# A change to a kernel

A Trainium2 kernel in Tile. Each change is traced through the code before it is run; then its result is given, and at the end why.

## The inputs

From the reference program:

~~~python
D_MODEL = 1024
BATCH = 1
SEQ = 1024
DEPTH = 2
N_MIXERS = 2
RMS_EPS = 1e-6
ROPE_THETA = 10000.0
Q_BLOCK = 128
MAX_POS_OFFSET = 4096
DA_HEADS = 8
DA_QK_DIM = 64
DA_V_DIM = 2 * DA_QK_DIM
DA_WIDTH = DA_HEADS * DA_V_DIM
MLA_HEADS = 8
MLA_Q_LORA = 384
MLA_KV_LORA = 256
MLA_NOPE = 128
MLA_ROPE = 64
MLA_V = 128
MLA_WIDTH = MLA_HEADS * MLA_V
MLA_IN = MLA_Q_LORA + MLA_KV_LORA + MLA_ROPE + MLA_WIDTH
kernel_name = "hybrid_diffattn_mla_adaln_encoder"
_drawn_inputs = setup_inputs
def setup_inputs(seed: int = 0) -> dict:
    key = jax.random.key(seed)
    ks = jax.random.split(key, 24)
    f32 = jnp.float32
    nrm = lambda k, shape, fan_in: jax.random.normal(k, shape, f32) * (fan_in ** -0.5)
    gain = lambda k, n: 1.0 + 0.02 * jax.random.normal(k, (n,), f32)
    D = D_MODEL
    x = jax.random.normal(ks[0], (BATCH, SEQ, D), f32)
    c = jax.random.normal(ks[1], (BATCH, D), f32)
    offs = jax.random.randint(ks[2], (BATCH, 1), 0, MAX_POS_OFFSET, dtype=jnp.int32)
    positions = offs + jnp.arange(SEQ, dtype=jnp.int32)[None, :]
    return {
        "x": x,
        "c": c,
        "positions": positions,
        "ada_w0": nrm(ks[3], (D, 3 * D), D),
        "ada_b0": 0.02 * jax.random.normal(ks[4], (3 * D,), f32),
        "norm_g0": gain(ks[5], D),
        "w_in0": nrm(ks[6], (D, 4 * DA_WIDTH), D),
        "lam_q1": 0.1 * jax.random.normal(ks[7], (DA_QK_DIM,), f32),
        "lam_k1": 0.1 * jax.random.normal(ks[8], (DA_QK_DIM,), f32),
        "lam_q2": 0.1 * jax.random.normal(ks[9], (DA_QK_DIM,), f32),
        "lam_k2": 0.1 * jax.random.normal(ks[10], (DA_QK_DIM,), f32),
        "subln_g": gain(ks[11], DA_V_DIM),
        "w_out0": nrm(ks[12], (DA_WIDTH, D), DA_WIDTH),
        "ada_w1": nrm(ks[13], (D, 3 * D), D),
        "ada_b1": 0.02 * jax.random.normal(ks[14], (3 * D,), f32),
        "norm_g1": gain(ks[15], D),
        "w_in1": nrm(ks[16], (D, MLA_IN), D),
        "q_a_norm_g": gain(ks[17], MLA_Q_LORA),
        "w_q_b": nrm(ks[18], (MLA_Q_LORA, MLA_HEADS * (MLA_NOPE + MLA_ROPE)), MLA_Q_LORA),
        "kv_a_norm_g": gain(ks[19], MLA_KV_LORA),
        "w_kv_b": nrm(ks[20], (MLA_KV_LORA, MLA_HEADS * (MLA_NOPE + MLA_V)), MLA_KV_LORA),
        "w_out1": nrm(ks[21], (MLA_WIDTH, D), MLA_WIDTH),
        "final_norm_g": gain(ks[22], D),
    }
def setup_inputs(seed=0):
    import zlib
    import numpy as np
    out = dict(_drawn_inputs(seed))
    spreads = {}
    factors = {'ada_b0': 2.765,
     'norm_g0': 6.017,
     'lam_q1': 200.0,
     'lam_k1': 64.0,
     'lam_q2': 8.0,
     'lam_k2': 8.0,
     'subln_g': 6.983,
     'ada_b1': 4.924,
     'norm_g1': 8.0,
     'q_a_norm_g': 8.0,
     'kv_a_norm_g': 8.0,
     'final_norm_g': 19.962}
    for name, (base, spread) in spreads.items():
        noise = np.random.default_rng([zlib.crc32(name.encode()), seed]).standard_normal(out[name].shape)
        drawn = base * np.exp(spread * noise) if base else spread * noise
        out[name] = __import__('jax').numpy.asarray(drawn.astype(out[name].dtype))
    for name, factor in factors.items():
        out[name] = (out[name] * factor).astype(out[name].dtype)
    return out
~~~

## The kernel

This version passes the check below. Parts that the changes do not touch are left out, as marked.

~~~python
import math
from contextlib import ExitStack, nullcontext
import numpy as np
import concourse.bass as bass
import concourse.tile as tile
from concourse import mybir
from concourse._compat import with_exitstack
from concourse.masks import make_identity
F32 = mybir.dt.float32
F32R = mybir.dt.float32r
I32 = mybir.dt.int32
BF16 = mybir.dt.bfloat16
AF = mybir.ActivationFunctionType
ALU = mybir.AluOpType
AX = mybir.AxisListType
PSUM = bass.MemoryType.PSUM
DRAM = bass.MemoryType.DRAM
P = 128
D = 1024
T = 1024
NT = T // P
KT = D // P
HF = 512
NH = 8
QL = 384
KVL = 256
EPS = 1e-6
_W = [("norm_g0", KT), ("ada_bsh0", KT), ("ada_bsc0", KT), ("norm_g1", KT), ("ada_bsh1", KT),
      ("ada_bsc1", KT), ("subln_g", 1), ("q_a_norm_g", 3), ("kv_a_norm_g", 2), ("inv", 1), ("ada_bg0", KT), ("ada_bg1", KT)]
VEC, NVEC = {}, 0
for _n, _c in _W:
    VEC[_n] = (NVEC, _c)
    NVEC += _c
DEF = 7
ROT = 3
DEF1 = 0
FILL0 = ((1, 2, 1, 1, 1, 0), (1, 1, 1, 1, 1, 1)) * 3 + ((1, 2, 1, 1, 1, 0), (1, 1, 1, 1, 1, 0))
FILL1 = ((1, 0, 1, 0), (0, 1, 0, 0)) * 4
SPL1 = 2
Z_PRE = 16
V_LATE = 6
# ... lines 42 to 54 stand in the diff
WV1 = 3
ADA_B = 4
X1_AT = 6
HL_V = (0, 1)
SKEW1 = 3
X_ACT0 = (0, 2)
X_CUT = 256
WARM = (8, 9)
SIN_AT = (4, 5, 7)
FIN_LAG = 1
SKEW = 1
PADL = 96 // 4
PADR = 96 // 4
GUARD = 2.0 ** 40
FMAX = 3.4028e38
LAM0 = 0.8 - 0.6 * math.exp(-0.3 * 0)
SC0 = 64 ** -0.5
SC1 = 192 ** -0.5
def f32v(ap):
    return ap.bitcast(F32)
@with_exitstack
def trunk(ctx: ExitStack, tc: tile.TileContext, A, out):
    nc = tc.nc
    SP, PE, V, S, G = nc.sync, nc.tensor, nc.vector, nc.scalar, nc.gpsimd
    def pool(stack, name, bufs=1, side="left", space=None):
        kw = dict(name=name, bufs=bufs, reuse_waits="tile")
        if space is not None:
            kw["space"] = space
            if space == DRAM:
                kw.pop("reuse_waits")
        else:
            kw["side"] = side
        return stack.enter_context(tc.tile_pool(**kw))
    const = pool(ctx, "const")
    sm = pool(ctx, "sm", bufs=4)
    padl = pool(ctx, "padl")
    padl.tile([P, PADL], F32, name="padl")
    pst = ExitStack()
    ps = None
    NB = {}
    psa = pool(ctx, "psacc", bufs=1, space=PSUM)
    turn = 0
    def psum(name, **tags):
        nonlocal ps, turn
        pst.close()
        NB.clear()
        NB.update(tags)
        turn = 0
        ps = pool(pst, name, bufs=1, space=PSUM)
    def bank(tag, name, shape=None):
        nonlocal turn
        if tag == "acc":
            turn += 1
            if (turn - 1) % (2 + NB.get("accx", 0)) < 2:
                return psa.tile([P, HF], F32, name=name, tag="acc", bufs=2)
            tag = "accx"
        return ps.tile(shape or [P, HF], F32, name=name, tag=tag, bufs=NB[tag])
    dr = pool(ctx, "dr", bufs=1, space=DRAM)
    padr = pool(ctx, "padr", side="right")
    padr.tile([P, PADR], F32, name="padr")
    wst = pool(ctx, "wst", side="right")
    vS = [[dr.tile([4, 2, P, 2, 4, P], F32, name=f"vS{l}_{f}") for f in range(2)] for l in range(2)]
    oS = dr.tile([NH, 2, 2, P, HF], F32, name="oS")
    oF = dr.tile([NH, 2, P, HF], F32, name="oF")
    tS = dr.tile([7, 4, P, HF], F32, name="tS")
    sS = dr.tile([4, 2, P, HF], F32, name="sS")
    x1S = dr.tile([NT, P, D], F32, name="x1S")
    zS = dr.tile([NH, 2, P, HF], F32, name="zS")
    gateS = [dr.tile([D], F32, name=f"gateS{l}") for l in range(2)]
    ident = const.tile([P, P], F32, name="ident")
    make_identity(nc, ident)
    ones = const.tile([P, P], F32, name="ones")
    V.memset(ones, 1.0)
    cosT = const.tile([P, T], F32, name="cosT")
# ... lines 129 to 135 left out
    for l in range(2):
        a_ = const.tile([P, KT], F32, name=f"moda{l}")
        b_ = const.tile([P, KT], F32, name=f"modb{l}")
        mods.append((part(f"norm_g{l}"), part(f"ada_bsh{l}"), part(f"ada_bsc{l}"), a_, b_))
    g8 = const.tile([P, 1], F32, name="g8")
    V.tensor_scalar(g8, part("subln_g"), 0.5 * (1.0 - LAM0) * math.sqrt(P) / GUARD, None, op0=ALU.mult)
# ... lines 142 to 149 left out
    def rsqrt8k(w):
        y, u = sm.tile([P, 1], F32, name="rq_y"), sm.tile([P, 1], F32, name="rq_t")
        V.tensor_scalar(y.bitcast(I32), w.bitcast(I32), -0.5, float(0x5F3759DF), op0=ALU.mult, op1=ALU.add)
        for c in (3.0, 12.0, 768.0):
            V.tensor_scalar(u, w, y[:, 0:1], y[:, 0:1], op0=ALU.mult, op1=ALU.mult)
            V.scalar_tensor_tensor(out=y, in0=u, scalar=-c, in1=y, op0=ALU.add, op1=ALU.mult)
# ... lines 156 to 167 left out
    def fetch_strip(srcs, nks):
        raws = []
        for src, nk in zip(srcs, nks):
            raw = wst.tile([P, HF], F32, name="wraw", tag="wraw", bufs=2)
            fetch_strip.last = SP.dma_start(raw[:, : nk * P], src).ins
            raws.append((raw, nk))
# ... lines 174 to 181 left out
    def split_raw(raw, nk, wp=None, pair_of=None):
# ... lines 183 to 194 left out
        for k in range(nk):
            hi.append(h_[:, k * P : (k + 1) * P])
            lo.append(l_[:, k * P : (k + 1) * P])
        load_strip.last = cp.ins
        return hi, lo
    def strip_half(w, rhs, half):
        hi, lo = w
        acc = bank("acc", "acc")
# ... lines 203 to 207 left out
    def gen_half(w, rhs, half, consume):
        hi, lo = w
        n = len(hi)
        for k in range(n):
            if k == 0:
                acc = bank("acc", "acc")
# ... lines 214 to 218 left out
    def gen_strips(items, ready):
        n = len(ready)
        raws = items[n][0]()
        for i, (_, rhs, consume) in enumerate(items):
            w = ready[i] if i < n else nxt
            nxt = ([], [])
            at = [0, 5][: len(raws)] if i >= n - 1 else []
            for half in range(2):
                for k, _ in enumerate(gen_half(w, rhs, half, lambda acc, half=half, consume=consume: consume(acc, half))):
                    if half == 1 and k in at:
                        for a, b in zip(nxt, split_raw(*raws.pop(0))):
                            a += b
                        if not raws and i + 2 < len(items):
                            raws = items[i + 2][0]()
                            at = at[: at.index(k) + 1]
# ... lines 234 to 248 left out
    class Stream:
# ... lines 250 to 252 left out
        def step(self, n):
            for _ in range(n):
                if next(self.gen, self) is self:
# ... lines 256 to 258 left out
    def rope(rp, acc, half, scale, eng=G):
# ... lines 260 to 265 left out
        else:
            S.mul(raw, acc, scale)
# ... lines 268 to 270 left out
        if eng is G:
# ... lines 272 to 294 left out
    def store_v(l, sp, acc, tt, fh, tag="vst", bufs=None):
# ... lines 296 to 303 left out
    def load_v(vp, l, h):
        vt = []
        for th in range(2):
            t = vp.tile([P, 2, 4, P], F32R, name="vt", tag="vt", bufs=3)
            SP.dma_start(f32v(t), vS[l][h // 4][h % 4, th])
            vt.append(t)
        return vt
    def transpose_p(p, pth, ptl, t, kh):
        tr = bank("tr", "tr", [P, 4, P])
        for j in range(4):
            kt = kh * 4 + j
            PE.transpose(tr[:, j, :], p[:, kt * P : (kt + 1) * P], ident)
        dst = slice(t * P, (t + 1) * P)
        mk["S"] = S.copy(pth[kh][:, :, dst], tr).ins
        mk["V"] = V.tensor_sub(ptl[kh][:, :, dst], tr, f32v(pth[kh][:, :, dst])).ins
# ... lines 319 to 321 left out
    def alloc_pt(ap_):
        pth = [ap_.tile([P, 4, 2 * P], F32R, name="pth", tag="pt", bufs=6) for _ in range(2)]
        ptl = [ap_.tile([P, 4, 2 * P], F32R, name="ptl", tag="pt", bufs=6) for _ in range(2)]
        return pth, ptl
    def softmax_part(ap_, s_ps, zs, bufs=3):
# ... lines 327 to 343 left out
    def mod_dot(w, bias, acc, c_):
        return V.tensor_tensor_reduce(out=w, in0=w, in1=c_, scale=0.5, scalar=bias, op0=ALU.mult, op1=ALU.add, accum_out=acc)
    def mod_pair(l, j, ws, c_):
        g, bsh, bsc, a_, b_ = mods[l]
        js = slice(j, j + 1)
        mod_dot(ws[0], bsh[:, js], b_[:, js], c_)
        mod_dot(ws[1], bsc[:, js], a_[:, js], c_)
        return V.scalar_tensor_tensor(out=a_[:, js], in0=a_[:, js], scalar=1.0, in1=g[:, js], op0=ALU.add, op1=ALU.mult).ins
    def gen_mods(load, c2):
        g, bsh, bsc, a_, b_ = mods[1]
        for j in range(KT):
            for i, (bias, acc) in enumerate(((bsh, b_), (bsc, a_))):
                mod_dot(load(A["ada_ss1"][j, i]), bias[:, j : j + 1], acc[:, j : j + 1], c2)
                if j == KT - 1 and i == 1:
                    V.scalar_tensor_tensor(out=a_, in0=a_, scalar=1.0, in1=g, op0=ALU.add, op1=ALU.mult)
                yield
    def inv_rms(ss, n):
        V.tensor_scalar(ss, ss, 1.0 / D, EPS, op0=ALU.mult, op1=ALU.add)
        return rsqrt(ss, n)
    def norm_x(ss, xs, on_act=()):
        y = inv_rms(ss, len(xs))
        for j, x_ in enumerate(xs):
            for piece in x_:
                if j in on_act:
                    S.mul(piece, piece, y[:, j : j + 1])
                else:
                    V.tensor_scalar(piece, piece, y[:, j : j + 1], None, op0=ALU.mult)
    def h_chunk(l, xn4, k, dst, hp, sub=G, wide=False, act=False, f32=None):
        _, _, _, a_, b_ = mods[l]
        if wide:
            tr = bank("cb", "trc", [P, D])[:, :HF].rearrange("p (j q) -> p j q", j=4)
        else:
            tr = bank("tr", "trh", [P, 4, P])
        for j in range(len(xn4)):
            nk = KT // len(xn4[j])
            PE.transpose(tr[:, j, :], xn4[j][k // nk][:, (k % nk) * P : (k % nk + 1) * P], ident)
        n = len(xn4)
        hh, hl = dst
        ak, bk = a_[:, k : k + 1], b_[:, k : k + 1]
        tmp = f32.rearrange("p (j q) -> p j q", j=4) if f32 is not None else hp.tile([P, n, P], F32, name="h32", tag="h32", bufs=2)
        h_chunk.act = S.activation(hh, tr[:, :n, :], AF.Identity, bias=bk, scale=ak).ins
        if act:
            h_chunk.act = S.activation(tmp, tr[:, :n, :], AF.Identity, bias=bk, scale=ak).ins
        else:
            V.tensor_scalar(tmp, tr[:, :n, :], ak, bk, op0=ALU.mult, op1=ALU.add)
# ... lines 389 to 409 left out
    def sq_piece(piece, dst, on_act):
        n = piece.shape[1]
        if on_act:
            junk = p1.tile([P, D], BF16, name="junk", tag="junk", bufs=1)
            return S.activation(junk[:, :n], piece, AF.Square, accum_out=dst)
        junk = p1.tile([P, D], BF16, name="junk2", tag="h32", bufs=2)
        return V.tensor_tensor_reduce(out=junk[:, :n], in0=piece, in1=piece, scale=1.0, scalar=0.0, op0=ALU.mult, op1=ALU.add, accum_out=dst)
    def sq_halves(pieces, dst):
        other = sm.tile([P, 1], F32, name="xs2")
        sq_piece(pieces[0], dst, True)
        sq_piece(pieces[1], other, False)
        V.tensor_add(dst, dst, other)
# ... lines 422 to 433 left out
    psum("ps1", accx=3, tr=1, cb=1)
    warm = bank("acc", "warm")
    def keep_busy(n):
        for _ in range(n):
# ... lines 438 to 450 left out
    def angles():
        V.tensor_copy(ang, posi)
        V.tensor_scalar(ang, ang, inv[:, 0:1], None, op0=ALU.mult)
# ... lines 454 to 459 left out
        V.tensor_scalar(kk, ang, float(1 / (2 * math.pi)), MAGIC, op0=ALU.mult, op1=ALU.add)
        V.tensor_scalar(kk, kk, -MAGIC, None, op0=ALU.add)
        yield
        for C in (C1, C2):
            V.scalar_tensor_tensor(out=ang, in0=kk, scalar=-C, in1=ang, op0=ALU.mult, op1=ALU.add)
        yield
        V.scalar_tensor_tensor(out=ang, in0=kk, scalar=-C3, in1=ang, op0=ALU.mult, op1=ALU.add)
# ... lines 467 to 470 left out
    c_last = V.scalar_tensor_tensor(out=crow[0:1, :], in0=th[0:1, :], scalar=1.0, in1=crow[0:1, :], op0=ALU.add, op1=ALU.mult).ins
    cb = bank("cb", "cb", [P, D])
# ... lines 473 to 484 left out
    for j in range(3):
        y0[j] = y_[:, j : j + 1]
        S.mul(xs0[j][0][:, :X_CUT], xs0[j][0][:, :X_CUT], y0[j])
    sq_halves([xs0[3][0][:, :HF], xs0[3][0][:, HF:]], ss0[:, 3:4])
    y0[3] = inv_rms(ss0[:, 3:4], 1)[:, 0:1]
    h_chunk.act = S.mul(xs0[3][0][:, :X_CUT], xs0[3][0][:, :X_CUT], y0[3]).ins
    def x_rest(j):
        V.tensor_scalar(xs0[j][0][:, X_CUT:], xs0[j][0][:, X_CUT:], y0[j], None, op0=ALU.mult)
    tabS = [dr.tile([4, 32, 256], F32, name=f"tabS{i}") for i in range(3)]
    nsin = p1.tile([P, 256], F32, name="nsin", tag="rot", bufs=3)
    def sines(n):
# ... lines 496 to 502 left out
        if n == 2:
            with tc.issue_after(m_last):
                V.tensor_mul(kk, kk, kk)
                V.tensor_scalar(kk, kk, -2.0, 1.0, op0=ALU.mult, op1=ALU.add)
# ... lines 507 to 513 left out
    vacc = [bank("acc", "vacc") for _ in range(4)]
    kacc = bank("acc", "kacc")
# ... lines 516 to 522 left out
    for k in range(-1, KT + SKEW):
        if k + 1 < KT:
# ... lines 525 to 531 left out
            if k < 0:
                with tc.issue_after(h_chunk.act):
                    wv0.append(split_wv(vraw))
# ... lines 535 to 556 left out
        if 0 <= k < KT:
# ... lines 558 to 562 left out
            if k + 1 < KT:
                with tc.issue_after(h_chunk.act):
                    wv0.append(split_wv(vraw))
# ... lines 566 to 592 left out
    for j in range(2):
        V.tensor_scalar(xs1[2 + j][0], xs1[2 + j][0], yb[:, j : j + 1], None, op0=ALU.mult)
        S.mul(xs1[2 + j][1], xs1[2 + j][1], yb[:, j : j + 1])
# ... lines 596 to 600 left out
    vacc = [bank("acc", "vacc") for _ in range(4)]
# ... lines 602 to 615 left out
    def v0_tile(tt, fh, wv):
        half, tl = tt // 4, tt % 4
        acc = bank("acc", "vps")
# ... lines 619 to 646 left out
    def silu_gate(tp, acc):
        th = tp.tile([P, HF], F32, name="zth", tag="rp", bufs=6)
        gz = wst.tile([P, HF], F32, name="gz", tag="gz", bufs=3)
        S.activation(th, acc, AF.Tanh, scale=0.5)
        V.scalar_tensor_tensor(out=gz, in0=th, scalar=1.0, in1=acc, op0=ALU.add, op1=ALU.mult)
# ... lines 652 to 659 left out
    for h in range(NH):
# ... lines 661 to 668 left out
    for i, _ in enumerate(gen_half(wk0, h0, 1, lambda acc: k_done(0)(acc, 1))):
# ... lines 670 to 673 left out
    for i, _ in enumerate(gen_half(wq0, h0, 1, lambda acc: q_done(0)(acc, 1))):
# ... lines 675 to 680 left out
    pm = pool(stm, "pm")
    mod_home[0] = lambda src: mod_load(src, pm, 3)
    stream0 = Stream(gen_strips(items[2:], [wz0]))
    lam4 = p1b.tile([P, 4, 64], F32, name="lam4", tag="lam", bufs=1)
    with tc.issue_after(mod_load.last):
        SP.dma_start(lam4, A["lam"].to_broadcast([P, 4, 64]))
    lp = sm.tile([P, 2], F32, name="lp")
    for i in range(2):
        V.tensor_mul(lam4[:, 2 * i, :], lam4[:, 2 * i, :], lam4[:, 2 * i + 1, :])
        V.reduce_sum(lp[:, i : i + 1], lam4[:, 2 * i, :], axis=AX.X)
    S.activation(lp, lp, AF.Exp)
    V.tensor_sub(neglam, lp[:, 1:2], lp[:, 0:1])
    V.tensor_scalar(neglam, neglam, -LAM0, None, op0=ALU.add)
    pend = [t for t in side.q if t]
    side.q.clear()
    for t in pend[:4]:
        t()
    turn = 0
    stream0.step(Z_PRE)
    def q_tile(h, half, ti, zz, ep, mid=lambda i: None):
        ql = slice(ti * P, (ti + 1) * P)
        zs = [zz[:, ti : ti + 1], sm.tile([P, 1], F32, name="z1")]
        es = []
        qa, qb = QS[h][half]
        for c in range(2):
            s_ps = bank("sc", "s", [P, T])
            for src, fst in ((qa, True), (qb, False)):
                for kc in range(2):
                    PE.matmul(s_ps[:, kc * HF : (kc + 1) * HF], src[:, c, ql], KS[h][kc][:, c, :], start=fst, stop=not fst)
            with tc.issue_after(combined[-1]) if c == 0 and combined else nullcontext():
                es.append(softmax_part(None if c else ep, s_ps, zs[c], 1 if ep is a0a else 3))
            mid(c)
        e0, e1 = es
        z0, z1 = zs
        V.reciprocal(z1, z1)
        V.tensor_scalar(z1, z1, z0, neglam[:, 0:1], op0=ALU.mult, op1=ALU.mult)
        combined.append(V.scalar_tensor_tensor(out=e0, in0=e1, scalar=z1[:, 0:1], in1=e0, op0=ALU.mult, op1=ALU.add).ins)
        return e0
    first, combined = [], []
    for tt in range(8):
        if tt == V_LATE:
            psum("ps2", sc=2, tr=1, pv=1)
            zz0 = sm.tile([P, 4], F32, name="zz")
            first += [zz0, q_tile(0, 0, 0, zz0, a0a)]
        for _ in range(MODS[tt]):
            next(mods_g)
        for t in pend[4 + 2 * tt : 6 + 2 * tt]:
            t()
        v0_tile(tt, 1, wv1)
    assert next(mods_g, 0) == 0
    stm.close()
    st1b.close()
    st2b = ExitStack()
    a0b = pool(st2b, "a0b")
    def finish(o, y, l, h, half, dst, ap_, dgs):
        if dst is None:
            b, rb = bcast_rows(ap_, y, "osq", 4)
            def scale():
                in_turn(G.tensor_mul(t3(o), t3(o), rb))
                hooks.append(split)
            def split():
                if l == 1:
                    SP.dma_start(oF[h, half], o)
                    return
                with behind("S"):
                    S.copy(b.bitcast(F32R), o)
                in_turn(G.tensor_sub(o.bitcast(F32R), o, b))
                SP.dma_start(oS[h, half, 0], b)
                SP.dma_start(oS[h, half, 1], o)
            if l == 0 and (h, half) >= (NH - 2, 1):
                hooks.append(lambda: hooks.append(scale))
            else:
                hooks.append(scale)
            return
# ... lines 755 to 761 stand in the diff
            return
        hi, lo = dst
        S.copy(hi, o)
        V.tensor_sub(lo, o, f32v(hi))
    def head_out(o_, o, sq):
        S.activation(sq, o_, AF.Square, scale=1.0 / GUARD)
        S.mul(o, o_, g8[:, 0:1])
    def subln(o, sq, zz, half, h, dst):
        if dst is None:
            in_turn(G.tensor_mul(o, o, GZ[h][half]))
        else:
            V.tensor_mul(o, o, GZ[h][half])
        def rest():
            pt = bank("acc" if dst is None else "tr", "ssq")
            for j in range(4):
                PE.matmul(pt[:, j : j + 1], sq[:, j * P : (j + 1) * P], ones[:, 0:1], start=True, stop=True)
            w = sm.tile([P, 4], F32, name="sl_w")
            fin = sm.tile([P, 4], F32, name="sl_f")
            V.tensor_mul(fin, zz, zz)
            V.scalar_tensor_tensor(out=w, in0=fin, scalar=P * EPS / GUARD ** 2, in1=pt[:, 0:4], op0=ALU.mult, op1=ALU.add)
            V.scalar_tensor_tensor(out=fin, in0=fin, scalar=FMAX / GUARD ** 2, in1=w, op0=ALU.mult, op1=ALU.is_ge)
            V.tensor_scalar(w, w, 3.0e38, None, op0=ALU.min)
            y = rsqrt(w, 4)
            in_turn(G.tensor_mul(y, y, fin))
            finish(o, y, 0, h, half, dst, a0b if dst is None else None, sq)
        if dst is None and h < NH - 1:
            hooks.append(rest)
        else:
            rest()
    class Tail:
        def __init__(self, qp, t, e, zz, c):
            self.qp, self.t, self.e, self.zz, self.c = qp, t, e, zz, c
            self.mate = tails[1]
        def turn(self, kh):
            if kh == 0:
                self.pt = alloc_pt(self.c["pool"]) if self.t == 0 else self.mate.pt
                self.mate = None
            transpose_p(self.e, *self.pt, self.t, kh)
        def pv(self, kh):
            c, qp = self.c, self.qp
            if self.t == 0:
                return
            if kh == 0:
                if qp == 0:
                    c["vt"] = load_v(c["pool"], c["l"], c["h"])
                if qp % 2 == 0:
                    c["o_"] = bank("pv", "pv")
                    c["open"](qp // 2)
            cs = slice((qp % 2) * 256, (qp % 2) * 256 + 256)
            pv(c["o_"][:, cs], c["vt"], *self.pt, kh)
            if kh == 1 and qp % 2 == 1:
                c["close"](qp // 2, c["o_"], self.zz)
    tails, hooks = [None, None], []
    def run_tails(fill):
        prev, last = tails
        prev.turn(1)
        fill(0)
        last.turn(0)
        prev.pv(0)
        prev.pv(1)
        fill(1)
        last.turn(1)
        fill(2)
        last.pv(0)
        last.pv(1)
        tails[:] = [None, None]
    def after_scores(fill, n):
        prev, last = tails
        if last:
            last.turn(0)
        fill(n)
        if prev:
            prev.pv(0)
        fill(n + 1)
        new = hooks[:]
        if prev:
            prev.pv(1)
        fill(n + 2)
        for f in new:
            hooks.remove(f)
            f()
    def attn0(h, fills, extra=None, late=None):
        def close(half, o_, zz):
            if late and half == 1:
                ctx_["late"] = late(o_, zz)
                return
            o = a0b.tile([P, HF], F32, name="o", tag="o", bufs=2)
            sq = a0b.tile([P, HF], F32, name="osq", tag="osq", bufs=4)
            head_out(o_, o, sq)
            subln(o, sq, zz, half, h, None)
        ctx_ = dict(pool=a0b, l=0, h=h, open=lambda half: None, close=close)
        for qp in range(4):
            half = qp // 2
            if qp % 2 == 0:
                zz = first.pop(0) if first else sm.tile([P, 4], F32, name="zz")
            for t in range(2):
                fl = fills(qp * 2 + t)
                def fill(i):
                    if fl[i]:
                        stream0.step(fl[i])
                def mid(c):
                    if c == 0:
                        fill(0)
                        if tails[0]:
                            tails[0].turn(1)
                        fill(1)
                if first:
                    e0 = first.pop()
                else:
                    e0 = q_tile(h, half, (qp * 2 + t) % 4, zz, a0b, mid)
                    fill(2)
                    after_scores(fill, 3)
                side.tick()
                tails[:] = [tails[1], Tail(qp, t, e0, zz, ctx_)]
                if extra:
                    extra(qp * 2 + t)
        if late:
            run_tails(lambda i: extra(8 + i))
            while hooks:
                hooks.pop(0)()
            return ctx_["late"]
    def gate_steps0():
        gcol = sm.tile([P, KT], F32, name="gcol", tag="gcol", bufs=1)
        yield
        w = []
        for j in range(KT):
            while len(w) < min(2, KT - j):
                with tc.issue_after(mod_load.last):
                    w.append(mod_load(A["ada_g0"][j + len(w)], pg, 2))
            for _ in range(5):
                yield
            js = slice(j, j + 1)
            with behind("V"):
                mod_dot(w.pop(0), part("ada_bg0")[:, js], gcol[:, js], c2)
        SP.dma_start(gateS[0].rearrange("(p j) -> p j", p=P), gcol)
    gate0 = gate_steps0()
    for h in range(NH - 1):
        attn0(h, lambda i: FILL0[i], lambda i: next(gate0, None))
    assert next(gate0, 0) == 0
    def load_ot(dst, src):
        for part_, src_ in zip(dst, src):
            SP.dma_start(f32v(part_), src_)
    class OutW:
        def __init__(self, l, pre, npre, nraw):
            self.l, self.pre, self.npre, self.nraw, self.late, self.nlate = l, pre, npre, nraw, None, 0
            self.gb = pre.tile([P, D], F32, name="gb", tag="gb", bufs=1)
            SP.dma_start(self.gb, gateS[l][None, :].to_broadcast([P, D]))
        def fetch(self, f, h):
            raw = self.pre.tile([P, HF], F32, name="wor", tag="wor", bufs=self.nraw)
            SP.dma_start(raw, A[f"w_out{self.l}"][f, h])
            return raw
        def load(self, f, h, spare=False):
            return self.split(self.fetch(f, h), h, spare)
        def split(self, raw, h, spare=False):
            early = h < self.npre
            nb = 2 * self.npre if early else self.nlate
            wpool, tag = (self.pre if early else self.late), "wo"
            if spare:
                wpool, tag, nb = wst, "whl", 6
            hi = wpool.tile([P, HF], F32R, name="woh", tag=tag, bufs=nb)
            lo = wpool.tile([P, HF], F32R, name="wol", tag=tag, bufs=nb)
            with behind("S"):
                S.copy(hi, raw)
            in_turn(G.tensor_sub(lo, raw, f32v(hi)))
            return hi, lo
    def mm_o(acc, OT, W, h, gi, i, n=slice(0, HF)):
        oh, ol = OT[h][gi]
        c_ = slice(i * P, (i + 1) * P)
        mm3(acc[:, n], oh[:, c_], ol[:, c_], W[h][0][:, n], W[h][1][:, n], h == 0, h == NH - 1)
    class Pre:
        def __init__(self, OT, W0):
            self.OT, self.W0, self.accs, self.n = OT, W0, [], 0
        def step(self):
            if not self.accs:
                self.accs = [bank("acc", "oacc") for _ in range(2)]
            for i in range(2):
                mm_o(self.accs[i], self.OT, self.W0, self.n, 0, i)
            self.n += 1
    def out_proj(OT, ow, W0, pre, wpool, xpool, nlate, nx, xsrc, tile_done, group_done):
        nonlocal turn
        ow.late, ow.nlate = wpool, nlate
        for gi in range(2):
            fulls = []
            for i in range(4):
                full = xpool.tile([P, D], F32, name="xfull", tag="xfull", bufs=nx)
                SP.dma_start(full, xsrc[gi * 4 + i])
                fulls.append(full)
            for f in range(2):
                fs = slice(f * HF, (f + 1) * HF)
                first = gi == f == 0
                accs = list(pre.accs) if first else []
                if first:
                    turn = len(accs)
                accs += [bank("acc", "oacc") for _ in range(4 - len(accs))]
                W = []
                for h in range(NH):
                    W.append(W0[h] if first and h < len(W0) else ow.load(f, h))
                for h in range(NH):
                    for i in range(2 if first and h < pre.n else 0, 4):
                        mm_o(accs[i], OT, W, h, gi, i)
                    side.tick()
                for i in range(4):
                    y = wpool.tile([P, HF], F32, name="oy", tag="oy", bufs=2)
                    V.tensor_mul(y, accs[i], ow.gb[:, fs])
                    V.tensor_add(fulls[i][:, fs], fulls[i][:, fs], y)
                    if f:
                        tile_done(gi * 4 + i, fulls[i])
            group_done(gi, fulls)
    stX, stO = ExitStack(), ExitStack()
    xp = None
    def xt2k(name):
        return xp.tile([P, HF], F32R, name=name, tag="x", bufs=16)
    def pair(pl, name):
        return pl.tile([P, HF], F32R, name=name + "h"), pl.tile([P, HF], F32R, name=name + "l")
    def extra0(i):
        nonlocal xp, ow
        if i < Z_LAST:
            return
        if i == Z_LAST:
            stream0.step(99)
            side.flush()
            stW.close()
            stH.close()
            xp = pool(stX, "xp", side="right")
            OT.extend([(xt2k("oth0"), xt2k("otl0")), None] for _ in range(NH))
            op = pool(stO, "OT0", side="right")
            for h in EARLY:
                OT[h][1] = pair(op, f"ot{h}_")
            o7.append(op.tile([P, HF], F32, name="o7"))
            o7.append(op.tile([P, HF], F32, name="sq7"))
            pw = pool(stO, "pw0", side="right")
            ow = OutW(0, pw, *OW0)
            ot = [lambda h=h: load_ot(OT[h][0], [oS[h, 0, i] for i in range(2)]) for h in range(NH - 1)]
            todo.extend(pre_plan(ot, ow, OW0[0], W0))
        for _ in range(-(-len(todo) // max(1, 7 - i))):
            todo.pop(0)()
        for _ in range(PRE0[i]):
            pre0.step()
    def pre_plan(ot, ow, npre, W0):
        plan, raws = [], []
        for h in range(len(ot) + 2):
            if h < len(ot):
                plan.append(ot[h])
            if h < npre + 3:
                plan.append(lambda h=h: raws.append(ow.fetch(0, h)))
            if 2 <= h < npre + 5:
                plan.append(lambda h=h - 2: W0.append(ow.split(raws[h], h, h >= npre)))
        return plan
    EARLY = (0, 1, 2, NH - 1)
    OT, W0, o7, todo, ow = [], [], [], [], None
    pre0 = Pre(OT, W0)
    def late0(o_, zz):
# ... lines 1014 to 1020 stand in the diff
    st2a.close()
    stG.close()
    kpp = pool(ctx, "kpp")
    KP = [kpp.tile([P, HF], F32R, name=f"kps{f}") for f in range(2)]
    psum("ps3", accx=3, tr=2, m=1)
    sth = ExitStack()
    h1p = pool(sth, "h1")
    h1 = [[pair(h1p, f"h1_{k}"), None] for k in range(KT)]
    st3x = ExitStack()
    p3x = pool(st3x, "p3x")
    st3 = ExitStack()
    p3 = pool(st3, "p3")
    for h in range(3, NH - 1):
        OT[h][1] = pair(p3, f"ot{h}_")
    ss1 = [sm.tile([P, 4], F32, name="ss1") for _ in range(2)]
    def done0(tt, full):
        SP.dma_start(x1S[tt], full)
        junk = p3.tile([P, D], BF16, name="tjunk", tag="tjunk", bufs=1)
        S.activation(junk, full, AF.Square, accum_out=ss1[tt // 4][:, tt % 4 : tt % 4 + 1])
    w4, h1f, lm = [], {}, {}
    def strip1(i, wpool=None):
        return load_strip([A["w_s1"][i, f] for f in range(2)], [4, 4], wpool)
    def group0(gi, fulls):
        fulls = [[x_] for x_ in fulls]
        norm_x(ss1[gi], fulls, (2, 3) if gi else ())
        def chunk(k):
            if gi == 1:
                h1[k][1] = xt2k("h1h"), xt2k("h1l")
                h1f[k] = ut(f"h1f{k}", dt=F32)
            lm["V"] = h_chunk(1, fulls, k, h1[k][gi], p3x, V, f32=h1f[k] if gi else None)
        if gi == 0:
            side.add(*[None] * G_WAIT)
        side.add(*[lambda k=k: chunk(k) for k in ((0, 4, 1, 5, 2, 6, 3, 7) if gi else range(KT))])
        if gi == 0:
            side.add(lambda: w4.append(strip1(0)), None, lambda: w4.append(strip1(1, h1p)))
    ot = [lambda h=h: load_ot(OT[h][1], [oS[h, 1, i] for i in range(2)]) for h in range(NH - 1)]
    side.add(None, None, *ot[:3], tail0, *ot[3:])
    out_proj(OT, ow, W0, pre0, p3, p3x, *OP0, [A["x"][tt] for tt in range(NT)], done0, group0)
    st3.close()
    stO.close()
    stC = ExitStack()
    up = pool(stC, "u", side="right")
    def ut(name, spare=False, dt=F32R):
        return up.tile([P, HF], dt, name=name, tag="us" if spare else "u", bufs=4 if spare else 20)
    TC = {}
    cS = dr.tile([5, 2, 2, P, HF], F32, name="cS")
    stw = ExitStack()
    wp = pool(stw, "wp1", side="right")
    stL = ExitStack()
    lr = pool(stL, "lora", side="right")
    st4 = ExitStack()
    def rpt(name, dt=F32):
        return wp.tile([P, HF], dt, name=name, tag="rp", bufs=6)
    def kp_half(half, acc):
        rot, fin = rope(wp, acc, half, 1.0)
        def g():
            rot()
            r = fin()
            hi = rpt("kp_h", F32R)
            V.tensor_copy(hi, r)
            V.tensor_copy(KP[half][0:64], r[0:64])
            V.tensor_sub(KP[half][64:128], r[64:128], f32v(hi[64:128]))
        return g
    def h1q(q, half):
        return [h1[4 * q + k][half] for k in range(4)]
    def tmp4(name):
        return p4.tile([P, HF], F32, name=name, tag="zraw", bufs=6)
    def stage(eng):
        return tc.issue_after(lm[eng])
    def combos():
        t1d, t2d = [None] * 4, [None] * 4
        for n, d_ in ((2, t2d), (1, t1d)):
            for k in range(4):
                d_[k] = [ut(f"t{n}{x_}", n == 1 and k > 1) for x_ in "hl"]
        todo_ = []
        def split_t():
            n, k, t, dst = todo_.pop(0)
            dst = dst()
            TC.setdefault(n, {})[k] = dst
            with stage("S"):
                S.copy(dst[0], t)
            with stage("V"):
                V.tensor_sub(dst[1], t, f32v(dst[0]))
        def step(n, k, x, y, dst, y2=None, x2=None):
            t = tmp4(f"t{n}f")
            with stage("V"):
                V.tensor_sub(t, x, y)
                if y2 is not None:
                    V.tensor_sub(t, t, y2)
                if x2 is not None:
# ... lines 1111 to 1113 left out
            todo_.append((n, k, t, dst))
# ... lines 1115 to 1137 left out
        for k, _ in enumerate(gen_half(w, h1, half, consume)):
# ... lines 1139 to 1141 left out
    def lora(idx, dst, gvec, width, ws=None, first=None):
# ... lines 1143 to 1145 left out
        def put(i, half, acc):
            t = rpt("craw") if dst and i == 0 else lr.tile([P, HF], F32, name="craw", tag="craw", bufs=7)
# ... lines 1148 to 1155 left out
                lm["V"] = V.tensor_add(sums[half], sums[half], s2).ins
        def norm(half):
            pt = bank("tr", "cps", [P, 4, P])
            for j in range(4):
                PE.matmul(pt[:, 0, j : j + 1], sums[half][:, j * P : (j + 1) * P], ones[:, 0:1], start=True, stop=True)
            wv = sm.tile([P, 4], F32, name="c_w")
            V.tensor_scalar(wv, pt[:, 0, 0:4], 1.0 / width, EPS, op0=ALU.mult, op1=ALU.add)
            y = rsqrt(wv, 4)
            _, rb = bcast_rows(wp, y, "rp", 6)
            def rest():
                for i in range(n):
                    t = craw[i][half]
                    tc.keep_in_program_order(V.scalar_tensor_tensor(
                        out=t3(t), in0=t3(t), scalar=gvec[:, i : i + 1], in1=rb, op0=ALU.mult, op1=ALU.mult))
                norms.append(split)
            def split():
                for i in range(n):
# ... lines 1173 to 1176 left out
                    SP.dma_start(cS[dst + i, half, 0], f32v(hi))
                    SP.dma_start(cS[dst + i, half, 1], t)
            norms.append(lambda: norms.append(rest))
        for i, si in enumerate(idx):
            w = strip1(si) if i or ws is None else ws
            for half in range(2):
# ... lines 1183 to 1186 left out
                if i == n - 1:
                    norms.append(lambda half=half: norm(half))
    def first_halves(put):
        nonlocal p4
        g0 = kp_half(0, strip_half(w4[0], h1, 0))
        for _ in gen_half(w4[1], h1, 0, put):
# ... lines 1193 to 1198 left out
        for _ in range(17):
            side.add(None, None, lambda: next(cg), None, None)
        accs = []
        for _ in gen_half(w4[0], h1, 1, accs.append):
            side.tick()
        kp_half(1, accs[0])()
# ... lines 1205 to 1207 left out
    def z_fetch(p, parts):
        for m, f in parts:
            raw = p4.tile([P, HF], F32, name="zraw", tag="zraw", bufs=6)
            SP.dma_start(raw, A["w_s1"][6 + 2 * p + m, f])
            zraw.append(raw)
# ... lines 1213 to 1226 left out
    def z_weights():
        for _ in range(1, NH // 2):
# ... lines 1229 to 1240 left out
    def gate_out(h, half, c_, dst):
        th = wst.tile([P, HF], F32, name="zth", tag="gz", bufs=3)
        S.activation(th, c_, AF.Tanh, scale=0.5)
        V.scalar_tensor_tensor(out=dst, in0=th, scalar=1.0, in1=c_, op0=ALU.add, op1=ALU.mult)
        SP.dma_start(zS[h, half], dst)
    zw = z_weights()
    zq = [next(zw), next(zw)]
    def product(rhs):
        hi, lo = zq.pop(0)
        zq.append(next(zw, None))
        acc = bank("acc", "zacc")
# ... lines 1252 to 1254 left out
    def z_pair(p, late=lambda i: None):
        more = p + 1 < NH // 2
        u = rpt("zu")
        S.copy(u, product(h1q(0, 0)))
        acc = product(h1q(1, 0))
# ... lines 1260 to 1266 left out
        acc = product(TC[3])
# ... lines 1268 to 1270 left out
        acc = product(TC[1])
# ... lines 1272 to 1291 left out
    def v1_tile(tt, fh, sp, *buf):
        acc = bank("acc", "vps")
# ... lines 1294 to 1299 left out
    def load_ck(dst, n0, order):
        for i, half in order:
            dst[i][half] = ut("ckh"), ut("ckl")
            for j, t in enumerate(dst[i][half]):
                SP.dma_start(f32v(t), cS[n0 + i, half, j])
    kraw = []
    def late_z(i):
        if i == 0:
            load_ck(CK, 3, [(k, half) for half in range(2) for k in range(2)])
            for name, nk in (("w_qr", 3), ("w_kn", 2), ("w_qn", 3)):
                raw = p4.tile([P, HF], F32, name="zraw", tag="zraw", bufs=6)
                SP.dma_start(raw[:, : nk * P], A[name][0])
                kraw.append((raw, nk))
# ... lines 1313 to 1329 left out
    def gate_steps():
# ... lines 1331 to 1338 left out
        for i in range(2):
            with behind("V"):
                V.scalar_tensor_tensor(out=cg2[i], in0=gw[i], scalar=1.0, in1=cg2[i], op0=ALU.add, op1=ALU.mult)
        for j in range(KT):
# ... lines 1343 to 1347 left out
            js = slice(j, j + 1)
            for i in range(2):
                with behind("V"):
                    mod_dot(gw[i], part("ada_bg1")[:, js] if i == 0 else gcol1[:, js], gcol1[:, js], cg2[i])
# ... lines 1352 to 1411 left out
    def qn_done(h):
        def f(acc, half):
            hi, lo = xt2k("qn_h"), xt2k("qn_l")
            S.mul(hi, acc, SC1)
            V.scalar_tensor_tensor(out=lo, in0=acc, scalar=SC1, in1=f32v(hi), op0=ALU.mult, op1=ALU.subtract)
            QN.setdefault(h, [None, None])[half] = (hi, lo)
        return f
    def qp_done(h):
        def f(acc, half):
# ... lines 1421 to 1427 left out
            if h and half:
                late_q.append(g)
# ... lines 1430 to 1435 left out
    for h in range(NH):
# ... lines 1437 to 1439 left out
        steps1.append(16 if h % 2 == 0 else 10)
    stream1 = Stream(gen_strips(items, ws1))
    def scores1(h, half, ti, zz):
        c = h % 2
        ql = slice(ti * P, (ti + 1) * P)
        s_ps = bank("sc", "s1", [P, T])
# ... lines 1446 to 1461 left out
    def attn1(h, fills, extra=None, late=None):
# ... lines 1463 to 1465 left out
        def close(half, o_, zz):
# ... lines 1467 to 1470 left out
            V.scalar_tensor_tensor(out=o, in0=o_, scalar=0.5, in1=ctx_["gz"], op0=ALU.mult, op1=ALU.mult)
# ... lines 1472 to 1500 left out
    for n, steps in zip(V1_AT, (steps1[0] - 6, 0)):
        for tt in v1_left[:n]:
            v1_tile(tt, 1, ap, "pt", 6)
# ... lines 1504 to 1506 left out
    psum("ps5", sc=2, tr=1, pv=1)
    zz0 = sm.tile([P, 4], F32, name="zz1")
    first1 += [zz0, scores1(0, 0, 0, zz0)]
    for tt in v1_left:
        v1_tile(tt, 1, ap, "pt", 6)
# ... lines 1512 to 1515 left out
    for h in range(NH - 1):
# ... lines 1517 to 1526 left out
    class Seven:
# ... lines 1528 to 1537 left out
        def fetch_a(self, n, h):
            if self.kept[n][h] is None:
# ... lines 1540 to 1545 left out
        def split_a(self, n, h, eng=V):
            raw = self.kept[n][h]
            hi, lo, raw = self.raws.pop((n, h, "A")) if raw is None else (*self.home_a(n), raw)
# ... lines 1549 to 1554 left out
        def put(self, raw, hi, lo, eng):
# ... lines 1556 to 1558 left out
            if eng is G:
# ... lines 1560 to 1570 left out
        def mm(self, n, acc, h, i, c=slice(0, HF), start=False):
# ... lines 1572 to 1574 left out
    class Pre7:
        n = 0
        def step(self):
            if not self.n:
                self.accs = [bank("acc", "oy") for _ in range(2)]
            for i in range(2):
                sv.mm(0, self.accs[i], self.n, i, start=True)
# ... lines 1582 to 1625 left out
        for _ in range(PRE1[i]):
            pre1.step()
    def late1(o_, zz, gz):
        o, dgs = o7
        V.scalar_tensor_tensor(out=o, in0=o_, scalar=0.5, in1=gz, op0=ALU.mult, op1=ALU.mult)
        def f():
            V.reciprocal(zz, zz)
            finish(o, zz, 1, NH - 1, 1, o, None, dgs)
            for n, t in ((2, a11_), (3, dgs), (4, a12_), (5, a21_), (6, o)):
                sv.kept[n][3] = t
            V.tensor_add(dgs, a21_, o)
            V.tensor_sub(a21_, a11_, a21_)
            V.tensor_sub(a11_, dgs, a11_)
            V.tensor_sub(a12_, a12_, a11_)
        return f
    tail1 = attn1(NH - 1, lambda i: (0, 0, 0, 0), extra1, late1)
    SP.dma_start(a12_, oF[NH - 1, 0])
# ... lines 1643 to 1648 left out
    held = []
# ... lines 1650 to 1653 left out
    def add_to(tt, acc, f, a=0, b=HF, piece=False):
# ... lines 1655 to 1668 left out
        if f == early:
            V.tensor_scalar(w, ss, 1.0 / D, EPS, op0=ALU.mult, op1=ALU.add)
            G.tensor_mul(full[:, cs], full[:, cs], fg[:, cs])
        else:
            V.scalar_tensor_tensor(out=w, in0=ss, scalar=1.0 / D, in1=w, op0=ALU.mult, op1=ALU.add)
# ... lines 1674 to 1677 left out
        elif tt == 3:
            y4.append(rsqrt(w4, 4))
            G.tensor_scalar(y4[0], y4[0], -8192.0, None, op0=ALU.mult)
    def scale(tt, y):
        full, early = xs_[tt], tt // 4
        c1, c2_ = halves[early], halves[1 - early]
        def second():
            V.scalar_tensor_tensor(out=full[:, c2_], in0=full[:, c2_], scalar=y, in1=fg[:, c2_], op0=ALU.mult, op1=ALU.mult)
            SP.dma_start(out[tt][:, c2_], full[:, c2_])
        if tt == NT - 2:
            held.append(second)
        else:
            second()
        S.mul(full[:, c1], full[:, c1], y)
# ... lines 1692 to 1704 left out
    Y = pre1.accs + [ps.tile([P, HF], F32, name="oy", tag="y", bufs=2) for _ in range(2)]
# ... lines 1706 to 1714 left out
        for _ in range((3, 3, 2, 0)[i]):
            next(gen)
    Z = [bank("z", "oz") for _ in range(4)]
    sp = sv.splits(2)
    for h in range(4):
# ... lines 1720 to 1723 left out
        if h == 0:
            G.tensor_scalar(fg, fg, -1.0 / 8192, None, op0=ALU.mult)
# ... lines 1726 to 1742 left out
    Z = [bank("z", "oz") for _ in range(4)]
    for n, first, rows, acc, f, piece in ((3, True, 4, Z, 1, False), (4, False, 0, Z, 1, True), (5, False, 4, Y, 1, True)):
# ... lines 1745 to 1760 left out
    for tiles, a, b in LAST1:
        acc = {i: bank("z", "oyb") if a else Y[i] for i in tiles}
# ... lines 1763 to 1772 left out
def layout(inputs):
    I = {k: np.asarray(v) for k, v in inputs.items()}
# ... lines 1775 to 1791 left out
    for l in range(2):
# ... lines 1793 to 1802 left out
        A[f"w_out{l}"] = ca(wo.reshape(NH, P, 2, HF).transpose(2, 0, 1, 3))
# ... lines 1804 to 1814 left out
    wq = I["w_q_b"].reshape(QL, NH, 192)
    A["w_qn"] = strips(ca(wq[:, :, :P]).reshape(QL, NH * P), 3)
    A["w_qr"] = strips(ca(wq[:, :, P:]).reshape(QL, NH * 64), 3)
    wk = I["w_kv_b"].reshape(KVL, NH, 2 * P)
    A["w_kn"] = strips(ca(wk[:, :, :P]).reshape(KVL, NH * P), 2)
    A["w_v1"] = kf(ca(wk[:, :, P:]).reshape(KVL, NH * P))
# ... lines 1821 to 1837 left out
~~~

## The check

Each version is built for the chip and then run in the instruction-level simulator with its race detector on. The run must end, and the outputs must be finite and agree with the reference within bounds. A version can fail by a data race, a semaphore race, a deadlock, NaN or inf, wrong values, a read of memory that it has not written, or a refusal by the build. The simulator fills memory that was never written with NaN and refuses most reads of bytes that still belong to an earlier tile. Tile gives a tile its slot at its first write; tiles of one tag take their slots in the order in which the code first writes them, while other ready work may be reordered; a deadlock over slots is found when the kernel is built.

## Change 1, to the kernel above

~~~diff
--- before.py
+++ after.py
@@ -42,13 +42,13 @@
 MODS = (2, 1, 1, 1, 0, 0, 0, 0)
 V1_AT = (3, 2)
 NORM_AT = 4
-PRE0 = (0, 0, 0, 0, 0, 0, 1, 1, 1, 2, 1)
+PRE0 = (0, 0, 0, 0, 1, 1, 1, 1, 1, 1, 0)
 PRE1 = (0, 0, 0, 0, 0, 0, 0, 1, 1, 1, 1)
 OW0 = (3, 4)
 OP0 = (6, 4)
 LAST1 = (((0, 1), 0, HF), ((2,), 0, HF), ((3,), 0, 256), ((3,), 256, HF))
-Z_LAST = 4
-FILL7 = ((0, 1, 1, 1, 1, 0),) * 4
+Z_LAST = 2
+FILL7 = ((0, 1, 2, 1, 1, 0),) + ((0, 1, 1, 1, 1, 0),) * 2
 G_WAIT = 3
 G1_AT = 7
 VB = (3, 3)
@@ -755,7 +755,10 @@
         rb = bank("z" if l else "m", "rb")
         for j in range(4):
             js = slice(j * P, (j + 1) * P)
-            V.tensor_scalar(dgs[:, js], ident, y[:, j : j + 1], None, op0=ALU.mult)
+            if l:
+                S.mul(dgs[:, js], ident, y[:, j : j + 1])
+            else:
+                V.tensor_scalar(dgs[:, js], ident, y[:, j : j + 1], None, op0=ALU.mult)
             PE.matmul(rb[:, js], ones, dgs[:, js], start=True, stop=True)
         V.tensor_mul(o, o, rb)
         if l == 1:
@@ -1014,7 +1017,7 @@
         o, sq = o7
         head_out(o_, o, sq)
         return lambda: subln(o, sq, zz, 1, NH - 1, OT[NH - 1][1])
-    tail0 = attn0(NH - 1, lambda i: FILL7[i] if i < Z_LAST else (0,) * 6, extra0, late0)
+    tail0 = attn0(NH - 1, lambda i: FILL7[i] if i <= Z_LAST else (0,) * 6, extra0, late0)
     mk.clear()
     load_ot(OT[NH - 1][0], [oS[NH - 1, 0, i] for i in range(2)])
     st2b.close()
~~~

### Trace

1. The hunks, in order.
   - `PRE0` becomes `(0, 0, 0, 0, 1, 1, 1, 1, 1, 1, 0)`. The first `pre0.step()` moves from index 6 to index 4, which moves the two "oacc" tiles of PSUM tag "acc".
   - `Z_LAST` goes from 4 to 2, so the drain of `stream0`, the closing of `stW` and `stH`, and the opening of `xp`, `OT0` and `pw0` move to tile 2. `FILL7` shrinks to three rows.
   - `finish`: for `l == 1` the diagonal `dgs` is made by `S.mul` instead of `V.tensor_scalar`. It touches `dgs`, `ident`, `y`, and bank "z".
   - The `attn0` call for head 7 uses `FILL7[i]` for `i <= Z_LAST`.

2. Does `FILL7` run out of range? `fills(i)` is taken for i = 0..7. With `i <= 2` the indices are 0, 1, 2, and there are three rows. Rows 0, 1 and 2 give 5 + 4 + 4 = 13 steps. `extra(2)` comes after the fills of tile 2 and runs `stream0.step(99)`, so any remainder is taken there. From i = 3 the rows are zeros, and `if fl[i]` skips them. The indices agree.

3. Does the plan still supply weights before `pre0` reads them? `pre_plan` with 7 `ot` entries and `npre` 3 yields 7 loads, 6 fetches and 6 splits: 19 items.
   - i = 2: ceil(19/5) = 4 pops: ot0, f0, ot1, f1.
   - i = 3: ceil(15/4) = 4: ot2, f2, split0, ot3.
   - i = 4: ceil(11/3) = 4: f3, split1, ot4, f4. `W0` now has 2 entries and `pre0.step()` uses `W0[0]` and `OT[0][0]`.
   - i = 5: ceil(7/2) = 4: split2, ot5, f5, split3. i = 6: the last 3: ot6, split4, split5.
   - Steps at i = 4..9 use n = 0..5, and `W0[5]` exists from i = 6. The total is still 6 steps, as in 1+1+1+2+1. The supply holds.

4. Are the earlier loads of `oS[h, 0]` behind their stores? The latest is head 6, half 0. Its `close` comes at tile 5 of head 6, since pv of tile (qp 1, t 1) runs two tiles after its scores. `rest` follows at tile 6, `scale` at tile 7, `split` at tile 0 of head 7. The loads start at tile 2 of head 7, so every store is traced first and the tile dependency orders the DMA.

5. Is the gate row ready when `OutW` opens at tile 2? `assert next(gate0, 0) == 0` before head 7 means that `SP.dma_start(gateS[0]...)` was already traced. The broadcast load follows it in code.

6. `S.mul(dgs[:, js], ident, y[:, j : j + 1])`: an SBUF-to-SBUF activation scale with a `[P, 1]` operand, which ScalarE takes. `dgs` is fully written over the 128 columns of each js before `PE.matmul(rb[:, js], ones, dgs[:, js], ...)` reads it. `late1` later reuses `dgs` through V, and Tile orders engine against engine. Nothing fails here.

7. Which PSUM slots exist during head 7? `psum("ps2", sc=2, tr=1, pv=1)` is in force: "sc" is `[P, T]` F32, 4 KiB, two banks each, so 4 banks; "tr" 1, "pv" 1; `psa` has "acc" with `bufs=2`. That fills 8 banks. `NB` has no "accx", so in `bank`, `(turn - 1) % 2 < 2` always holds and every "acc" request goes to the two slots of `psa`.

8. When are those two slots taken by `Pre`? At the first `step`, `self.accs = [bank("acc", "oacc") for _ in range(2)]`, and `mm_o(self.accs[i], ...)` for i = 0 and 1 writes both. That is now in `extra0(4)`. They are read for the only time in `out_proj`, as `accs = list(pre.accs)` and then `V.tensor_mul(y, accs[i], ow.gb[:, fs])`, after the loop over all eight heads.

9. Does anyone else ask for "acc" in head 7 after tile 4? Follow the tails of head 7.
   - After tile 3, `tails` is [(qp 1, t 0), (qp 1, t 1)].
   - Tile 4: `prev` is (1, 0), whose `pv` returns because `self.t == 0`. Then `extra0(4)` runs. `tails` becomes [(1, 1), (2, 0)].
   - Tile 5: `prev` is (1, 1). `prev.pv(1)` has `kh == 1 and qp % 2 == 1`, so `c["close"](0, ...)` runs inside `after_scores`.
   - `late and half == 1` is false for half 0, so `head_out` and `subln(o, sq, zz, 0, 7, None)` run.
   - `if dst is None and h < NH - 1` is false for h = 7, so `rest()` runs at once: `pt = bank("acc" if dst is None else "tr", "ssq")`.
   So "ssq" is the third "acc" tile, first written after both "oacc" tiles in code order.

10. Was that collision present earlier? With `PRE0` first nonzero at 6, `extra0(6)` came after the `rest()` of tile 5, so "ssq" was traced and read before "oacc" took both slots. Head 6 half 1 runs its `rest` at tile 2, still before tile 4 in the new version. The sole request that changed sides is the one of head 7, half 0.

11. Can an "oacc" slot be released before "ssq" is written? Its last accumulation needs `mm_o(..., h = 7, gi = 0, ...)`, reading `OT[7][0]`. That is filled by `load_ot(OT[NH - 1][0], [oS[NH - 1, 0, i] ...])`. `oS[7, 0]` is stored by `split` inside `finish`, on `o` scaled by `rb`, which comes from `y`, which comes from `w`, computed from `pt[:, 0:4]`, the "ssq" tile. The cycle is: ssq slot → release of oacc → head 7 matmul → `oS[7, 0]` → ssq. Reordering of ready work cannot break it, since tiles of one tag are first written in code order, both slots go to "oacc" first, and each is held until its reader.

12. Remaining place: `late0` for half 1 passes `dst = OT[NH - 1][1]`, so its `rest` takes "tr", and `finish` for l = 0 takes "m"; neither adds to the "acc" queue. The SBUF totals of the earlier `xp`, `OT0` and `pw0` pools cannot be formed, because lines that they rest on are left out.

13. Weighing: steps 2 to 6 close. Steps 7 to 11 give a slot cycle on two PSUM banks that is certain on every schedule, and it is found when the kernel is built. The forecast is a deadlock over the "acc" tag between the two "oacc" accumulators and the "ssq" tile of head 7, half 0.

Verdict before the run: it deadlocks (chance of passing: 3 in 100).

### Result

The version deadlocked.

~~~text
DeadlockException: Deadlock detected!
Tile wraw_7787 (needed by I-7788, InstDMACopy from kernel.py::172) is waiting for a slot of tag 'wraw' (without tag= or offset=, a tile's tag is its name) of pool 'wst' (bufs=2); all of that tag's slots are held by wraw_7751, wraw_7753.
Tile wor_7107 (needed by I-7108, InstDMACopy from kernel.py::914) is waiting for a slot of tag 'wor' (without tag= or offset=, a tile's tag is its name) of pool 'pw0' (bufs=4); all of that tag's slots are held by wor_6692, wor_6737, wor_6745, wor_6851.
Tile ssq_6823 (needed by I-6824, InstMatmult from kernel.py::780) is waiting for a slot of tag 'acc' of pool 'psacc' (bufs=2); all of that tag's slots are held by oacc_6747, oacc_6748.
If the tiles on a line above must be live at the same time, raise bufs= for their tag or give some of them another tag.
  line 1837, in kernel: with tile.TileContext(nc) as tc:
~~~

## Trying a fix

Steps 7 to 11 found this fault. On the message's third line, ssq_6823 waits for tag 'acc' of pool 'psacc' (bufs=2), held by oacc_6747 and oacc_6748. The first pre0.step() has to follow head 7's half-0 rest(), which tile 5 traces before extra0(5).

~~~diff
--- before.py
+++ after.py
@@ -43,5 +43,5 @@
 V1_AT = (3, 2)
 NORM_AT = 4
-PRE0 = (0, 0, 0, 0, 1, 1, 1, 1, 1, 1, 0)
+PRE0 = (0, 0, 0, 0, 0, 1, 1, 1, 1, 1, 1)
 PRE1 = (0, 0, 0, 0, 0, 0, 0, 1, 1, 1, 1)
 OW0 = (3, 4)
~~~

At tile 5, after_scores traces "ssq" and its read before extra0(5) requests both "oacc" tiles, so the cycle is gone. Six steps remain, at indices 5 to 10, using W0[0] to W0[5], all appended by index 6. The other two waiting tiles look like followers of the stall. The remaining risk is the earlier pool turnover at Z_LAST = 2, whose space totals rest on left-out lines; the build's arrival at slot scheduling makes that risk small. Chance of passing: 86 in 100.

The patched version passed the check.

The entry for ssq_6823 is the third of the tile lines, which is the fourth line of the message as printed. The run confirms that requesting "ssq" before the accumulators removes the cycle; the patched version was not run on a chip. The patch cures the fault by order alone. It gives up the step at index 4 and puts one back at index 10, and still starts a tile earlier than index 6. It also shows that the pools opened at `Z_LAST = 2` fit. The `S.mul` hunk passed only along with the rest.

## Why change 1 failed

The deciding rule is given with the check: tiles of one tag are first written in code order, so once all slots of the tag are held a later request waits for an earlier holder's last use, even when that use depends on the request itself. Before the change `PRE0` began at index 6, so the sum-of-squares tile of head 7, half 0, requested in tile 5, came first and was read before the accumulators took both slots.

On a chip. The build stops while the instructions are being ordered, so no program exists and nothing reaches a chip.

The trace in hindsight. The forecast was right. Step 11 decided it, resting on the slot count of step 7 and the order found in step 9. Step 9 names `extra0(4)` before the update of `tails`, where the code updates `tails` first; nothing turns on that. Recounted: 19 plan items popped 4, 4, 4, 4, 3; 13 fill steps; 4 + 1 + 1 + 2 = 8 banks. The failing run settles the "acc" cycle. The patched version keeps `Z_LAST = 2` and the same SBUF pools and passed, so the SBUF total of step 12 fits. The trace did not foresee the waits on `wor` and `wraw`. Both were gone once the order on "acc" alone was mended, which agrees with their following from the same stall.

To carry over. When long-lived accumulators are first written earlier, list every later request for the same tag until they are read, and check whether one that finds all slots held feeds the accumulators' own last matmul or read.
